# A change to a kernel

A Trainium2 kernel in raw Bass. Each change is traced through the code before it is run; then its result is given, and at the end why.

## The inputs

From the reference program:

~~~python
D_MODEL = 2048
BATCH = 1
SEQ = 256
DEPTH = 2
N_A_LAYERS = DEPTH // 2
N_B_LAYERS = DEPTH - N_A_LAYERS
SSM_WIDTH = D_MODEL // 2
SSM_GROUP = 16
SSM_GROUPS = SSM_WIDTH // SSM_GROUP
SSM_STATE = 64
DT_MIN = 0.001
DT_MAX = 0.1
N_HEADS = 16
HEAD_DIM = 128
N_KV_HEADS = 4
HEADS_PER_KV = N_HEADS // N_KV_HEADS
ATTN_WIDTH = N_HEADS * HEAD_DIM
KV_WIDTH = N_KV_HEADS * HEAD_DIM
N_BRANCH = 3
CMP_BLOCK = 32
CMP_STRIDE = 16
SEL_BLOCK = 64
N_SELECT = 16
WINDOW = 512
Q_BLOCK = 64
B_IN_WIDTH = ATTN_WIDTH * (1 + N_BRANCH) + N_BRANCH * N_HEADS
LN_EPS = 1e-5
DEEPNORM_ALPHA = (2 * DEPTH) ** 0.25
DEEPNORM_BETA = (8 * DEPTH) ** -0.25
MASK_VALUE = -1e30
FORCE_SCORE = 1e6
DEPTH_2 = 1
DIFF_WIDTH = D_MODEL // 2
SB_WIDTH = D_MODEL - DIFF_WIDTH
DIFF_QK_DIM = 64
DIFF_V_DIM = 2 * DIFF_QK_DIM
DIFF_HEADS = DIFF_WIDTH // DIFF_V_DIM
SB_HEAD_DIM = 128
SB_HEADS = SB_WIDTH // SB_HEAD_DIM
D_FF = 4 * D_MODEL
ROPE_THETA = 500000.0
ROPE_FRACTION_DEN = 4
BLOCK_Q = 128
def setup_inputs(seed=0):
    out = dict(first_inputs(seed))
    for name, value in second_inputs(seed + 1).items():
        if name != "x":
            out[name + "_2"] = value
    return out
def setup_inputs(seed=0):
    import zlib
    import numpy as np
    out = dict(_drawn_inputs(seed))
    spreads = {}
    factors = {'a_lam_re': 64.0,
     'a_b_re': 3.596,
     'a_b_im': 3.661,
     'a_c_re': 3.674,
     'a_c_im': 3.496,
     'a_b_glu': 38.178,
     'cmp_pos_k': 61.542,
     'cmp_pos_v': 8.0,
     'lambda_q1_2': 8.0,
     'lambda_k1_2': 8.0}
    for name, (base, spread) in spreads.items():
        noise = np.random.default_rng([zlib.crc32(name.encode()), seed]).standard_normal(out[name].shape)
        drawn = base * np.exp(spread * noise) if base else spread * noise
        out[name] = jnp.asarray(drawn.astype(out[name].dtype))
    for name, factor in factors.items():
        out[name] = (out[name] * factor).astype(out[name].dtype)
    return out
~~~

## The kernel

This version passes the check below. Parts that the changes do not touch are left out, as marked.

~~~python
import math
import numpy as np
import concourse.bass as bass
from concourse import mybir
F32 = mybir.dt.float32
F32R = mybir.dt.float32r
ALU = mybir.AluOpType
ACT = mybir.ActivationFunctionType
AX_X = mybir.AxisListType.X
P = 128
TOK = 256
NT = TOK // P
DM = 2048
KT = DM // P
COLS = 512
SLOTS = 8
SPLIT = 4
LEAD = 3
SSM_W = DM // 2
CB = SSM_W // P
# ... lines 21 to 23 left out
HEADS, KVH, HD = 16, 4, 128
# ... lines 25 to 29 left out
ALPHA = 4.0 ** 0.25
# ... lines 31 to 36 left out
LN_EPS, NORM_EPS = 1e-5, 1e-6
LAM_INIT = 0.8 - 0.6 * math.exp(-0.3 * 0)
PARAM_DMAS = 7
GROUP_STEPS, QUARTER_STEPS = 55, 8
U_AIN, U_GLU, U_AOUT, U_KV, U_NSA = 0, 4, 5, 7, 14
U_BOUT, U_QKV, U_WOUT, U_MLP = 30, 34, 46, 50
G_AIN, G_GLU, G_AOUT, G_KV, G_NSA = 0, 4, 6, 10, 16
G_BOUT, G_QKV, G_WOUT, G_MLP = 32, 36, 48, 52
N_UNITS = 82
OUT_ORDER = ([(c, k) for c in range(2) for k in range(6)] + [(c, k) for c in range(2) for k in (6, 7)]
# ... lines 47 to 52 stand in the diff
        self.eng, self.sem, self.base, self.n = eng, sem, 0, 0
    def inc(self, ins):
        ins.then_inc(self.sem, 1)
        self.n += 1
        return self.base + self.n
    def wait(self, value=None):
        self.eng.wait_ge(self.sem, self.base + self.n if value is None else value)
    def link(self, ins):
        self.inc(ins)
        self.wait()
_CONST = {}
# ... lines 64 to 73 left out
        at, width = _CONST[name]
        c[:, at:at + width] = value.reshape(P, width)
    row, col = np.arange(P)[:, None], np.arange(P)[None, :]
# ... lines 77 to 83 left out
    cos, sin = np.ones((P, TOK), np.float32), np.zeros((P, TOK), np.float32)
# ... lines 85 to 103 left out
def build(nc, ins, out):
    from contextlib import ExitStack
    ctx = ExitStack()
    base = 16640
    top = [base]
    def at(name, shape, dt, offset):
        return nc.alloc_sbuf_tensor_at(name, shape, dt, offset=offset)
    def sem(name):
        return ctx.enter_context(nc.semaphore(name))
    K1 = 1024
    RAW = at("raw", [P, SLOTS, 2, COLS], F32, base)
# ... lines 115 to 118 left out
    X = at("x_rows", [P, NT, DM], F32, base + 96 * K1)
    HH = at("h_high", [P, KT, TOK], F32R, base + 112 * K1)
    HL = at("h_low", [P, KT, TOK], F32R, base + 128 * K1)
    placed = {}
    def region(start, limit):
        place = [start]
        def take(name, shape, dt=F32):
            size = int(np.prod(shape[1:])) * 4
            t = at(name, shape, dt, base + place[0])
            placed[name] = base + place[0]
            place[0] += (size + 31) // 32 * 32
            assert place[0] <= limit, (name, place[0], limit)
            return t
        return take
    END = 207 * K1 + 500
    small = region(144 * K1, 157 * K1)
    CST = small("constants", [P, CONST_W])
    PR = small("param_rows", [P, 2, P])
    PT = small("param_cols", [P, 2, P])
    LDT = small("log_dt_rows", [P, 2])
    TMP = small("transposed_tmp", [P, 2, 2, TOK])
    def const(name):
        a, w = _CONST[name]
        return CST[:, a:a + w]
    ID = const("ident")
    CAUSAL_R = small("causal_rounded", [P, P], F32R)
    ID_R = small("ident_rounded", [P, P], F32R)
    STATS = at("ln_stats", [P, NT, 4, 6], F32, placed["param_rows"])
    CS = at("chunk_squares", [P, NT, 4], F32, placed["param_rows"] + 256)
    MV = small("mean_var", [P, NT, 2])
    RSTD = small("rstd", [P, 8])
    MHALF = small("minus_half", [P, 8])
    TINY = small("tiny", [P, 2])
    MS = small("mean_squares", [P, 8])
    HNC = small("head_gains", [P, 2])
# ... lines 154 to 161 left out
    KD = ssm("tap_blocks", [P, 2, 3, P])
# ... lines 163 to 180 left out
    BB = core("b_powers", [P, 2, QST, PH, 2, 16])
# ... lines 182 to 193 left out
    HS = comp("cmp_sums", [P, 2, NCMP, KVH + 1])
# ... lines 195 to 204 left out
    NM = nsa("neg_max", [P, 2, 8])
    RS = nsa("row_sum", [P, 2, 8])
    OS = nsa("out_scale", [P, 2, 8])
    YB = OB[:, 0, :, :]
    PTC = nsa("cmp_probs_cols", [P, 2, COLS])
    GT = at("gate_cols", [P, TOK], F32, placed["probs"])
# ... lines 211 to 219 stand in the diff
    DV = att("diff_v_rows", [P, NT, COLS])
    SQ = att("sb_q_cols", [P, 4, TOK])
    SK = att("sb_k_cols", [P, 4, TOK])
    SV = att("sb_v_rows", [P, NT, COLS])
# ... lines 224 to 227 left out
    SB = att("stick_b", [P, 2, 384])
    SC = att("stick_c", [P, 2, 384])
    RT = att("rotary_tmp", [P, 2, TOK])
# ... lines 231 to 236 stand in the diff
    SUM = mlp("hidden_sums", [P, 2, COLS])
    HID = mlp("hidden_tmp", [P, 2, COLS])
    GF = mlp("last_gain", [P, DM])
    ACC = [ctx.enter_context(nc.psum_tensor(f"acc{i}", [P, NT, COLS], F32)) for i in range(2)]
    BANKS = [ctx.enter_context(nc.psum_tensor(f"banks{i}", [P, 2, COLS], F32)) for i in range(2)]
    BK = [BANKS[i // 2][:, i % 2, :] for i in range(4)]
# ... lines 243 to 246 left out
    slot_used = sem("slot_used")
    acc_free = sem("acc_free")
    act_part = sem("act_part")
    h_ready = sem("h_ready")
    tr_full = sem("tr_full")
    tr_tmp = sem("tr_tmp")
    split_done = sem("split_done")
# ... lines 254 to 257 left out
    bc_in, kvp_in, gain_in = sem("bc_in"), sem("kvp_in"), sem("gain_in")
    dve_steps, pool_steps = sem("dve_steps"), sem("pool_steps")
    params_full, params_done = sem("params_full"), sem("params_done")
    rows_ready = sem("rows_ready")
    tile_full, tile_rows = sem("tile_full"), sem("tile_rows")
    out_ready = sem("out_ready")
# ... lines 264 to 281 left out
    a_full, b_full, c_full = sem("a_full"), sem("b_full"), sem("c_full")
# ... lines 283 to 286 left out
    sb_abs, sb_act = sem("sb_abs"), sem("sb_act")
    x_rows = sem("x_rows")
# ... lines 289 to 294 stand in the diff
    def rows_cols(w, row0, col0):
        return w[bass.ds(row0, 2 * P), bass.ds(col0, COLS)].rearrange("(k p) n -> p k n", p=P)
    A_IN, A_GLU, A_OUT, KV_W = ins["a_w_in"][0], ins["a_w_glu"][0], ins["a_w_out"][0], ins["kv_w"]
# ... lines 298 to 314 left out
        def slot(unit, s, src, view=None):
# ... lines 316 to 321 left out
        def unit_wide(unit, w, col0, row0=0):
# ... lines 323 to 382 left out
    TR_X, TR_X1, TR_Y, TR_H, TR_MIX, TR_H2 = 0, 8, 16, 24, 32, 48
    @block.tensor
    def _(pe):
# ... lines 386 to 402 left out
        def gemm(unit, group, mode, xh=XH, xl=XL, ready=None, extras=None, s0=0, s1=SLOTS, kt0=0, parity=None):
# ... lines 404 to 412 left out
        def tiles_apart(unit, pair, kt0, start, xh, xl):
            for t in range(NT):
                for s in range(SPLIT, SLOTS):
                    if t == 0:
                        pe.wait_ge(lo_ready, unit * SLOTS + s + 1)
                    for j in range(2):
                        kt = kt0 + 2 * (s - SPLIT) + j
                        for n, (xa, wa) in enumerate(((xh, WH), (xh, WL), (xl, WH))):
                            ins_ = nc.tensor.matmul(PAIRS[pair][:, t, :], xa[:, kt, t * P:(t + 1) * P], wa[:, s % SPLIT, j, :],
                                                    start=start and s == SPLIT and j == 0 and n == 0,
                                                    stop=s == SLOTS - 1 and j == 1 and n == 2)
                    if t:
# ... lines 425 to 434 stand in the diff
            ins_.then_inc(tr_full, 1)
        def split_ready(first):
            return lambda s: pe.wait_ge(split_done, first + s + 1)
        def tiles_ready(first):
            return lambda s: pe.wait_ge(split_done, first + TURN_ORDER.index((1, s // 2)) + 1) if s % 2 == 0 else None
        def transposes(first, rows, ready=None, i0=0, i1=8):
            for i in range(i0, i1):
                n = first + i
                if ready is not None:
                    ready(i)
                if i >= 4:
                    pe.wait_ge(tr_tmp, n - 3)
                for j in range(2):
                    for t in range(NT):
                        kt = 2 * i + j
                        ins_ = nc.tensor.transpose(BK[i % 4][:, (j * NT + t) * P:(j * NT + t + 1) * P],
                                                   rows[:, t, kt * P:(kt + 1) * P], ID)
                ins_.then_inc(tr_full, 1)
# ... lines 453 to 627 left out
        gemm(U_KV, G_KV, "cols", ready=tiles_ready(TR_X1), extras=later_turns)
# ... lines 629 to 657 left out
        for kt in range(KT):
            for n, (xa, wi) in enumerate(((XH, 0), (XH, 1), (XL, 0))):
                ins_ = nc.tensor.matmul(BK[3][0:GATES, 0:TOK], GWS[wi][:, kt, :], xa[:, kt, :],
                                        start=kt == 0 and n == 0, stop=kt == KT - 1 and n == 2)
# ... lines 662 to 667 stand in the diff
        def group(g, more):
            def scores(n):
                if n == 0:
                    pe.wait_ge(acc_free, g * 4 + (G_NSA + 1))
# ... lines 672 to 725 left out
            for i in range(2):
                for j in range(2):
                    for t in range(NT):
                        h = 2 * i + j
                        ins_ = nc.tensor.transpose(BK[i][:, (j * NT + t) * P:(j * NT + t + 1) * P],
                                                   YB[:, t, h * P:(h + 1) * P], ID)
                ins_.then_inc(tr_full, 1)
            pe.wait_ge(tr_tmp, g * 2 + (TR_Y + 2))
# ... lines 734 to 743 stand in the diff
            for b in range(2):
                pe.wait_ge(rot_raw, 2 * n + b + 1)
                ins_ = nc.tensor.matmul(ACC[pair][:, b, :], const("rotate"),
# ... lines 747 to 801 left out
            nc.tensor.matmul(BK[1][:, P:TOK], const("ones"), c[:, TOK:384], start=False, stop=True,
                             skip_group_check=True).then_inc(sb_summed, 1)
# ... lines 804 to 824 left out
                        head_turn(order, 4 * j + 4)
# ... lines 826 to 839 stand in the diff
                if i >= 4:
                    pe.wait_ge(split_done, TR_H2 + i - 3)
                for j in range(2):
                    for t in range(NT):
                        kt = 2 * i + j
                        ins_ = nc.tensor.transpose(BK[i % 4][:, (j * NT + t) * P:(j * NT + t + 1) * P],
                                                   X[:, t, kt * P:(kt + 1) * P], ID)
                ins_.then_inc(tr_full, 1)
# ... lines 848 to 860 left out
        def wide(unit, free, pairs, ready=None, extras=None):
# ... lines 862 to 896 left out
    def _(act):
        seen = [SLOTS]
        def high(base_, n=1):
            for _ in range(n):
                p = seen[0]
                seen[0] += 1
                s = p % SLOTS
                act.wait_ge(raw_in[s], base_ * 2 + 16 * (p // SLOTS + 1))
                if not isinstance(base_, int) or base_ + p >= SPLIT:
                    act.wait_ge(slot_used, base_ + (p - SPLIT + 1))
                first_one = isinstance(base_, int) and base_ + p == SLOTS
                nc.scalar.activation(WH[:, s % SPLIT, :, :], RAW[:, s, :, :], ACT.Copy).then_inc(hi_ready, SLOTS + 1 if first_one else 1)
        def unit(base_=0, first=None, extras=None, ticks=SLOTS):
            for s in range(ticks):
                high(base_)
                if s == 0 and first is not None:
                    first()
                if extras is not None:
                    extras(s)
        def done(ticks, base_=0):
            act.wait_ge(slot_used, base_ + ticks)
        def squares(c):
            cols = slice(c * COLS, (c + 1) * COLS)
# ... lines 920 to 937 stand in the diff
                (PR[96:128, 1, :], ins["cmp_pos_v"])]
        for dst, src in rows:
            act.dma_start(dst, src).then_inc(ssm_in, 16)
        def params_copy(n, i):
            act.wait_ge(params_full, n)
            nc.scalar.activation(PT[:, i, :], ACC[1][:, n - 1, 0:P], ACT.Copy).then_inc(params_done, 1)
        def x_cols(i0, i1):
            for i in range(i0, i1):
                act.wait_ge(tr_full, TR_X + i + 1)
                for j in range(2):
                    kt = 2 * i + j
# ... lines 949 to 1150 left out
        for c in range(2):
# ... lines 1152 to 1154 left out
            for m in range(4):
                bias = PT[:, 0, 72 + 4 * c + m:73 + 4 * c + m]
                if c == 0 and m == 0:
                    act.wait_ge(glu_bias, 1)
                nc.scalar.activation(ACC[c][:, m // 2, (m % 2) * TOK:(m % 2 + 1) * TOK], ACC[c][:, m // 2, (m % 2) * TOK:(m % 2 + 1) * TOK],
                                     ACT.Tanh, scale=0.5, bias=bias).then_inc(act_part, 1)
# ... lines 1161 to 1167 stand in the diff
                act.wait_ge(split_done, first + m - 1)
            for j in range(4):
# ... lines 1170 to 1179 stand in the diff
            done(SLOTS * (unit_ + 1))
            nc.scalar.activation(dst, ACC[group % 2][:, 0, :], ACT.Copy, scale=scale).then_inc(act_part, 1)
        def flat(x):
            return x.rearrange("p m t -> p (m t)")
# ... lines 1184 to 1188 left out
        unit(ticks=SLOTS - 3)
        unit(first=lambda: kvc_high(0))
        unit(first=lambda: kvc_high(1))
        unit(first=lambda: half_copy(U_KV + 2, G_KV + 2, flat(KS[:, 0:2, :])))
# ... lines 1193 to 1197 left out
        unit(first=lambda: half_copy(U_KV + 4, G_KV + 3, VS[:, 0, :]))
        unit(first=lambda: half_copy(U_KV + 5, G_KV + 4, flat(KW[:, 0:2, :])))
        unit(first=lambda: half_copy(U_KV + 6, G_KV + 5, VW[:, 0, :]))
# ... lines 1201 to 1246 left out
        def q_epilogue(g):
            act.wait_ge(slot_used, g * 32 + SLOTS * (U_NSA + 5))
            nc.scalar.activation(flat(QT[:, 0:2, :]), ACC[0][:, 0, :], ACT.Copy, scale=HD ** -0.5).then_inc(act_part, 1)
        done(SLOTS * (U_NSA + 1))
        nc.scalar.activation(flat(QT[:, 0:2, :]), ACC[0][:, 0, :], ACT.Copy, scale=HD ** -0.5).then_inc(act_part, 1)
        first_tick = SLOTS * (U_NSA + 1)
        assert seen[0] == first_tick + LEAD, (seen[0], first_tick)
        with act.Fori(0, 3) as g:
            seen[0] = LEAD
            group(g, True, g * 32 + first_tick)
# ... lines 1257 to 1269 stand in the diff
            done(SLOTS * (unit_ + 1))
            if n >= 2:
                act.wait_ge(a_full, 8)
            for b in range(2):
                nc.scalar.activation(flat(dst[:, 2 * b:2 * b + 2, :]), ACC[n % 2][:, b, :], ACT.Copy,
                                     scale=64 ** -0.5 if n % 2 == 0 else 1.0).then_inc(rot_raw, 1)
        def qkv_epilogue(n):
            j, kind = divmod(n, 6)
# ... lines 1278 to 1289 stand in the diff
                ins_ = nc.scalar.activation(JUNK[:, t, :], BK[3][:, t * P:(t + 1) * P], ACT.Square,
                                            accum_out=SM[:, order % 2, 8 + t:9 + t])
            ins_.then_inc(ss_act, 1)
        def head_copy(kind, order):
            act.wait_ge(tr_full, TR_MIX + order + 1)
            act.wait_ge(split_done, TR_MIX + order - 1)
            nc.scalar.activation(TMP[:, order % 2, 0, :], BK[2][:, 0:TOK], ACT.Identity, bias=0.0,
                                 scale=HNC[:, kind:kind + 1]).then_inc(tr_tmp, 1)
        def second_stage(kind, j, i):
            for h in range(4):
# ... lines 1300 to 1323 left out
                else:
                    if i == 4 * h:
# ... lines 1326 to 1329 left out
                        nc.scalar.activation(a, a, ACT.Ln, bias=1.0).then_inc(sb_act, 1)
                    if i == 4 * h + 4:
                        act.wait_ge(f_dve, 2 * n + 2)
                        nc.scalar.activation(SA[:, n % 2, :], SB[:, n % 2, :], ACT.Exp).then_inc(sb_act, 1)
                    if i == 4 * h + 6:
                        norm_squares(order)
                    if i == 4 * h + 9:
                        head_copy(1, order)
# ... lines 1338 to 1343 stand in the diff
                    second_stage("sb", j - 1, 8 * kind + s)
            unit(first=(lambda n=n: qkv_epilogue(n - 1)) if n else None, extras=beside)
        for n in range(12):
            high(0)
            if n == 0:
                qkv_epilogue(11)
            for i in (2 * n, 2 * n + 1):
                second_stage("sb", 1, i)
        def gained(chunk):
            for i in (2 * chunk, 2 * chunk + 1):
                act.wait_ge(tr_full, TR_H2 + i + 1)
                for j in range(2):
                    kt = 2 * i + j
                    ins_ = nc.scalar.activation(XH[:, kt, :], BK[i % 4][:, j * TOK:(j + 1) * TOK], ACT.Copy,
                                                scale=PT[:, 0, 48 + kt:49 + kt])
# ... lines 1359 to 1364 left out
        for ticks, chunks in ((8, (0, 1)), (8, (2,)), (4, ())):
# ... lines 1366 to 1383 left out
        def quarter(q, base_, last, extras=None):
# ... lines 1385 to 1402 left out
    def _(v):
        steps = Steps(v, dve_steps)
        seen = [SLOTS]
        V = nc.vector
        def low(base_, n=1):
            for _ in range(n):
                p = seen[0]
                seen[0] += 1
                v.wait_ge(hi_ready, base_ + (p + 1))
                k = p % SPLIT
                V.tensor_tensor(WL[:, k, :, :], RAW[:, p % SLOTS, :, :], WH[:, k, :, :].bitcast(F32), ALU.subtract).then_inc(
                    lo_ready, SLOTS + 1 if isinstance(base_, int) and base_ + p == SLOTS else 1)
        def unit(base_=0, first=None, extras=None, ticks=SLOTS):
            for s in range(ticks):
                low(base_)
                if s == 0 and first is not None:
                    first()
                if extras is not None:
                    extras(s)
        def flat(x):
            return x.rearrange("p m t -> p (m t)")
# ... lines 1424 to 1429 left out
        def split(high, low_, src, sem_=None):
# ... lines 1431 to 1439 left out
        def split_turned(first, i0=0, i1=8):
            for i in range(i0, i1):
                v.wait_ge(tr_tmp, first + i + 1)
                split(XH[:, 2 * i:2 * i + 2, :], XL[:, 2 * i:2 * i + 2, :], TMP[:, i % 2, :, :])
# ... lines 1444 to 1730 left out
        def tile_residual(t, chunk, group, alpha):
            xr = X[:, t, chunk * COLS:(chunk + 1) * COLS]
            ins_ = V.scalar_tensor_tensor(xr, xr, alpha, ACC[group % 2][:, t, :], ALU.mult, ALU.add)
            if t:
                ins_.then_inc(acc_free, 1)
                v.wait_ge(acc_free, group + 1)
            else:
                steps.link(ins_)
            steps.link(V.bn_stats(STATS[:, t, chunk, :], xr))
            steps.link(V.bn_aggr(MV[:, t, :], STATS[:, t, :, :]))
            V.tensor_scalar(MS[:, t:t + 1], MV[:, t, 1:2], LN_EPS, None, ALU.add, ALU.bypass).then_inc(ms_rows, 1)
        def tile_normed(t, c):
            xr = X[:, t, c * COLS:(c + 1) * COLS]
            V.tensor_scalar(xr, xr, MV[:, t, 0:1], RSTD[:, t:t + 1], ALU.subtract, ALU.mult).then_inc(tile_rows, 1)
        def tile_split(first, m):
            t, b = TURN_ORDER[m]
# ... lines 1747 to 1800 stand in the diff
            ins_ = V.tensor_scalar(dst, ACC[group % 2][:, 1, :], scale, None, ALU.mult, ALU.bypass)
            ins_.then_inc(acc_free, 1)
# ... lines 1803 to 1811 left out
        unit(ticks=SLOTS - 3)
        unit(first=lambda: kvc_low(0))
# ... lines 1814 to 1824 left out
        unit(first=positions)
        unit(first=lambda: half_copy(U_KV + 2, G_KV + 2, flat(KS[:, 2:4, :])))
# ... lines 1827 to 1833 left out
        unit(first=lambda: half_copy(U_KV + 4, G_KV + 3, VS[:, 1, :]))
# ... lines 1835 to 1840 left out
        unit(first=lambda: half_copy(U_KV + 5, G_KV + 4, flat(KW[:, 2:4, :])))
# ... lines 1842 to 1844 left out
        V.tensor_tensor(GWS[1][:, :, :], GW[:, :, :], f32(GWS[0][:, :, :]), ALU.subtract).then_inc(gate_split, 1)
# ... lines 1846 to 1851 stand in the diff
                                      None, ALU.mult, ALU.bypass))
        steps.wait()
        def group(g, more, base_):
            def maxima(n):
                v.wait_ge(s_full, g * 10 + (n + 1))
                if n < 2:
                    c = CP[:, n, :, :]
                    bias = const("cmp_bias")[:, 16 * n:16 * n + 16].unsqueeze(1).to_broadcast([P, 4, 16])
# ... lines 1860 to 1941 left out
        with v.Fori(0, 3) as g:
            seen[0], steps.base, steps.n = LEAD, g * per + n0, 0
            group(g, True, g * 32 + first_tick)
            assert steps.n == per, steps.n
# ... lines 1946 to 1987 stand in the diff
            for b in range(2):
                v.wait_ge(rot_full, 2 * n + b + 1)
                d = dst[:, 2 * b:2 * b + 2, :]
                wide = [P, 2, TOK]
                ins_ = V.tensor_tensor(RT[:, :, :], ACC[group % 2][:, b, :].rearrange("p (m t) -> p m t", m=2),
                                       const("sin").unsqueeze(1).to_broadcast(wide), ALU.mult)
                steps.inc(ins_)
                steps.link(V.tensor_tensor(d, d, const("cos").unsqueeze(1).to_broadcast(wide), ALU.mult))
                ins_ = V.tensor_tensor(d, d, RT[:, :, :], ALU.add)
                if b:
                    ins_.then_inc(acc_free, 1)
                else:
                    steps.link(ins_)
        def qkv_epilogue(n):
# ... lines 2002 to 2009 stand in the diff
            V.tensor_scalar(SM[:, r, 18:20], SM[:, r, 8:10], 1.0 / HD, NORM_EPS, ALU.mult, ALU.add).then_inc(ms_dve, 1)
# ... lines 2011 to 2078 left out
                    if i == 4 * h + 10:
                        head_split(order, 8 + 4 * j + h)
# ... lines 2081 to 2093 stand in the diff
                qkv_epilogue(11)
            for i in (2 * n, 2 * n + 1):
                second_stage("sb", 1, i)
        def gained_left(chunk):
            for i in (2 * chunk, 2 * chunk + 1):
                v.wait_ge(tr_tmp, TR_H2 + i + 1)
                for j in range(2):
                    kt = 2 * i + j
                    ins_ = V.scalar_tensor_tensor(XL[:, kt, :], BK[i % 4][:, j * TOK:(j + 1) * TOK], PT[:, 0, 48 + kt:49 + kt],
                                                  f32(XH[:, kt, :]), ALU.mult, ALU.subtract)
                ins_.then_inc(split_done, 1)
        for c, ticks in enumerate((4, 0, 8, 8)):
# ... lines 2106 to 2108 left out
                gained_left(1)
            if c == 3:
# ... lines 2111 to 2117 stand in the diff
        def last_chunk(s):
            if s == 0:
# ... lines 2120 to 2145 left out
        def quarter(q, base_, last, extras=None):
            for j in range(8):
# ... lines 2148 to 2152 left out
                ticks = SLOTS - LEAD if last and j == 7 else SLOTS
# ... lines 2154 to 2161 left out
            quarter(q, q * 64 + base_, False)
            assert steps.n == per, steps.n
# ... lines 2164 to 2170 stand in the diff
        steps = Steps(pool, pool_steps)
        GP.memset(PR[:, 0, :], 0.0).then_inc(pool_steps, 1)
        pool.wait_ge(pool_steps, 1)
        tiles = lambda w: w.rearrange("(k p) -> k p", p=P)
        rows = [(PR[0:16, 0, :], tiles(ins["ln_g"][0])), (PR[16:32, 0, :], tiles(ins["ln_b"][0])),
# ... lines 2176 to 2179 left out
        for dst, src in rows:
# ... lines 2181 to 2189 left out
        def rsqrt(n, t0=0, t1=NT):
            pool.wait_ge(ms_rows, n)
            GP.tensor_tensor(RSTD[:, t0:t1], MS[:, t0:t1], MHALF[:, t0:t1], ALU.pow).then_inc(rstd_rows, 1)
# ... lines 2193 to 2199 left out
        for half in range(2):
# ... lines 2201 to 2212 left out
            for n in range(4):
                t, part_ = n % 2, slice(n // 2 * COLS, (n // 2 + 1) * COLS)
                xr = X[:, t, half * DM // 2 + n // 2 * COLS:half * DM // 2 + (n // 2 + 1) * COLS]
                pool.wait_ge(slot_used, U_KV * SLOTS + 3 + 16 * half + 4 * n)
                steps.link(GP.tensor_tensor(xr, xr, GB[:, 0, part_], ALU.mult))
                pool.wait_ge(slot_used, U_KV * SLOTS + 5 + 16 * half + 4 * n)
                ins_ = GP.tensor_tensor(xr, xr, GB[:, 1, part_], ALU.add)
                if half and n == 3:
# ... lines 2221 to 2236 stand in the diff
            GP.tensor_tensor(SM[:, r, 20:22], SM[:, r, 18:20], MHALF[:, 0:2], ALU.pow).then_inc(r_pool, 1)
        def second_stage(kind, j, i):
            for h in range(4):
# ... lines 2240 to 2244 left out
                else:
                    if i == 4 * h + 5:
                        pool.wait_ge(sb_act, 3 * n + 3)
                        d = SA[:, n % 2, :].rearrange("p (b q) -> p b q", b=3)[:, 0:3:2, :]
                        GP.tensor_tensor(d, d, const("strict").unsqueeze(1).to_broadcast([P, 2, P]), ALU.mult).then_inc(f_pool, 1)
                    if i == 4 * h + 7:
                        head_rsqrt(order)
        for j in range(2):
            for kind in ("diff", "sb"):
                for i in range(24):
# ... lines 2255 to 2261 stand in the diff
         "b_w_in", "b_w_out", "ln_g", "ln_b", "ln1_2", "w_in_2", "lambda_q1_2", "lambda_k1_2", "lambda_q2_2",
         "lambda_k2_2", "diff_head_norm_2", "sb_head_norm_2", "w_out_2", "ln2_2", "w_mlp_in_2", "w_mlp_out_2", "ln_f_2"]
# ... lines 2264 to 2278 left out
~~~

## The check

Each version is built for the chip and then run in the instruction-level simulator with its race detector on. The run must end, and the outputs must be finite and agree with the reference within bounds. A version can fail by a data race, a semaphore race, a deadlock, NaN or inf, wrong values, a read of memory that it has not written, or a refusal by the build. The simulator fills memory that was never written with NaN and refuses most reads of bytes that still belong to an earlier tile.

## Change 1, to the kernel above

~~~diff
--- before.py
+++ after.py
@@ -47,6 +47,7 @@
              + [(c, k) for c in (2, 3) for k in range(SLOTS)])
 OUT_DONE = [14, 16, 24, 32]
 GLU_ORDER = [(0, 0), (0, 1), (0, 2), (1, 0), (1, 1), (0, 3), (1, 2), (1, 3)]
+NATURAL = [0, 1, 2, 3, 4, None, None, None, 5, 6, 7] + [None] * 5
 TURN_ORDER = [(0, 0), (0, 1), (1, 0), (1, 1), (0, 2), (1, 2), (0, 3), (1, 3)]
 class Steps:
     def __init__(self, eng, sem):
@@ -211,9 +212,9 @@
     GW = at("gate_w", [P, KT, GATES], F32, base + kv_end)
     GWS = [at("gate_w_high", [P, KT, GATES], F32R, base + kv_end + 3 * K1),
            at("gate_w_low", [P, KT, GATES], F32R, base + kv_end + 6 * K1)]
-    blk2 = region(157 * K1, END)
-    GB2 = blk2("gain_bias", [P, 2, DM])
-    HN = blk2("normed_rows", [P, NT, DM])
+    HN = at("normed_rows", [P, NT, DM], F32, base + 173 * K1)
+    GB2 = at("gain_bias", [P, 2, DM], F32, base + 181 * K1)
+    SQR = at("row_squares_out", [P, COLS], F32, base + 199 * K1)
     att = region(157 * K1, END)
     DQ = att("diff_q_cols", [P, 4, TOK])
     DK = att("diff_k_cols", [P, 4, TOK])
@@ -231,6 +232,8 @@
     ON = att("head_rows", [P, 2, NT, HD])
     JUNK = att("squares", [P, NT, HD])
     SM = att("head_small", [P, 2, 24])
+    RR = att("root_columns", [P, TOK])
+    RD = at("root_diagonals", [P, NT, P], F32, placed["rotary_tmp"])
     LAM4 = at("lambda_rows", [P, 4, 64], F32, base + 206 * K1)
     LSM = at("lambda_small", [P, 8], F32, base + 207 * K1)
     mlp = region(157 * K1, END)
@@ -289,6 +292,8 @@
     row_squares = sem("row_squares")
     ms_rows, rstd_rows = sem("ms_rows"), sem("rstd_rows")
     lam_in, hn_in = sem("lam_in"), sem("hn_in")
+    ln_cols_in, ln_cols = sem("ln_cols_in"), sem("ln_cols")
+    root_diag, root_cols, root_tables = sem("root_diag"), sem("root_cols"), sem("root_tables")
     lam_dve, lam_act = sem("lam_dve"), sem("lam_act")
     gelu_done, hid_dve, hid_high, hid_part = sem("gelu_done"), sem("hid_dve"), sem("hid_high"), sem("hid_part")
     natural_done = sem("natural_done")
@@ -425,10 +430,10 @@
                         ins_.then_inc(slot_used, 1)
                 if t == 0:
                     ins_.then_inc(tile_full, 1)
-        def tile_turn(first, t, b):
+        def tile_turn(first, t, b, rows=0):
             if t:
                 pe.wait_ge(tr_tmp, first + TURN_ORDER.index((0, b)) + 1)
-            pe.wait_ge(tile_rows, 4 * t + b + 1)
+            pe.wait_ge(tile_rows, rows + 4 * t + b + 1)
             for j in range(4):
                 kt = 4 * b + j
                 ins_ = nc.tensor.transpose(BK[b][:, j * P:(j + 1) * P], X[:, t, kt * P:(kt + 1) * P], ID)
@@ -662,6 +667,8 @@
         ins_.then_inc(gate_full, 1)
         gemm(U_NSA, G_NSA, "cols")
         pe.wait_ge(gate_tanh, 1)
+        pe.wait_ge(ln_cols_in, 32)
+        nc.tensor.transpose(BK[2][:, P:P + 32], PR[0:32, 1, :], ID[0:32, 0:32])
         for t in range(NT):
             ins_ = nc.tensor.transpose(BK[2][:, t * GATES:(t + 1) * GATES], GT[0:GATES, t * P:(t + 1) * P], ID[0:GATES, 0:GATES])
         ins_.then_inc(gate_full, 1)
@@ -734,10 +741,22 @@
         with pe.Fori(0, 3) as g:
             group(g, True)
         group(3, False)
-        for u in range(4):
+        for u in range(3):
             gemm(U_BOUT + u, G_BOUT + u, "rows", HH, HL,
                  ready=(lambda s: pe.wait_ge(split_done, TR_Y + s + 1)) if u == 0 else None)
-        transposes(TR_H, HN, lambda i: pe.wait_ge(rows_ready, 5 + i // 2))
+        pe.wait_ge(acc_free, G_BOUT + 2)
+        for s in range(SPLIT):
+            tick((U_BOUT + 3) * SLOTS + s, s, "rows", (G_BOUT + 3) % 2, 2 * s, s == 0, False, HH, HL)
+        tiles_apart(U_BOUT + 3, (G_BOUT + 3) % 2, 2 * SPLIT, False, HH, HL)
+        for b in range(4):
+            tile_turn(TR_H, 0, b, 8)
+        for b in range(2):
+            tile_turn(TR_H, 1, b, 8)
+        def root_columns():
+            pe.wait_ge(root_diag, 1)
+            for t_ in range(NT):
+                ins_ = nc.tensor.matmul(BK[3][:, t_ * P:(t_ + 1) * P], const("ones"), RD[:, t_, :], start=True, stop=True)
+            ins_.then_inc(root_cols, 1)
         def rotate(n):
             pair = [G_QKV, G_QKV + 1, G_QKV + 6, G_QKV + 7][n] % 2
             dst = (DQ, DK)[n % 2]
@@ -826,14 +845,18 @@
         for n in range(12):
             j, kind = divmod(n, 6)
             def beside(s, n=n, j=j, kind=kind):
+                if n == 0 and s in (1, 3):
+                    tile_turn(TR_H, 1, 2 + s // 2, 8)
                 if s == 1 and kind in (1, 2):
                     rotate(2 * j + kind - 1)
+                if n == 1 and s == 5:
+                    root_columns()
                 if kind >= 3:
                     second_stage("diff", j, 8 * (kind - 3) + s)
                 elif j:
                     second_stage("sb", j - 1, 8 * kind + s)
             gemm(U_QKV + n, G_QKV + n, "rows" if kind in (2, 5) else "cols",
-                 ready=split_ready(TR_H) if n == 0 else None, extras=beside)
+                 ready=tiles_ready(TR_H) if n == 0 else None, extras=beside)
         def residual_turns(chunk):
             pe.wait_ge(acc_free, G_WOUT + chunk + 1)
             for i in (2 * chunk, 2 * chunk + 1):
@@ -920,18 +943,6 @@
             for t in range(NT):
                 ins_ = nc.scalar.activation(HN[:, t, cols], X[:, t, cols], ACT.Square, accum_out=CS[:, t, c:c + 1])
             ins_.then_inc(row_squares, 1)
-        def turned(first, gain, bias=None):
-            for i in range(8):
-                m = first + i
-                act.wait_ge(tr_full, m + 1)
-                if not isinstance(m, int) or m >= 2:
-                    act.wait_ge(split_done, m - 1)
-                for j in range(2):
-                    kt = 2 * i + j
-                    ins_ = nc.scalar.activation(TMP[:, i % 2, j, :], BK[i % 4][:, j * TOK:(j + 1) * TOK], ACT.Identity,
-                                                scale=PT[:, 0, gain + kt:gain + kt + 1],
-                                                bias=0.0 if bias is None else PT[:, 0, bias + kt:bias + kt + 1])
-                ins_.then_inc(tr_tmp, 1)
         rows = [(PR[0:32, 1, :], ins["a_lam_re"][0].rearrange("(s w) p -> s (w p)", w=2)),
                 (PR[32:64, 1, :], ins["a_lam_im"][0].rearrange("(s w) p -> s (w p)", w=2)),
                 (LDT[64:96, :], ins["a_log_dt"][0].rearrange("(s w) -> s w", w=2)),
@@ -1161,7 +1172,7 @@
         high(0)
         unit()
         unit()
-        def tile_turned(first, m, gain, bias):
+        def tile_turned(first, m, row, gain, bias):
             t, b = TURN_ORDER[m]
             act.wait_ge(tr_full, first + 4 * t + b + 1)
             if m >= 2:
@@ -1170,10 +1181,10 @@
                 kt = 4 * b + j
                 ins_ = nc.scalar.activation(TMP[:, m % 2, :, :].rearrange("p j t -> p (j t)")[:, j * P:(j + 1) * P],
                                             BK[b][:, j * P:(j + 1) * P], ACT.Identity,
-                                            scale=PT[:, 0, gain + kt:gain + kt + 1], bias=PT[:, 0, bias + kt:bias + kt + 1])
+                                            scale=PT[:, row, gain + kt:gain + kt + 1], bias=PT[:, row, bias + kt:bias + kt + 1])
             ins_.then_inc(tr_tmp, 1)
         for m in range(8):
-            tile_turned(TR_X1, m, 0, 16)
+            tile_turned(TR_X1, m, 0, 0, 16)
             if m in (3, 5, 6):
                 high(0)
         def half_copy(unit_, group, dst, scale=1.0):
@@ -1257,13 +1268,19 @@
         seen[0] = first_tick + 96 + LEAD
         group(3, False, 0)
         for u in range(4):
-            unit()
-        for c in range(4):
-            act.wait_ge(x_rows, c + 1)
-            squares(c)
-        turned(TR_H, gain=32)
-        act.wait_ge(lam_dve, 1)
-        nc.scalar.activation(LSM[:, 0:2], LSM[:, 0:2], ACT.Exp).then_inc(lam_act, 1)
+            unit(ticks=SLOTS if u < 3 else SLOTS - LEAD)
+        act.wait_ge(ln_cols, 1)
+        for m in range(8):
+            tile_turned(TR_H, m, 1, 0, 16)
+            if m in (3, 5, 6):
+                high(0)
+        def row_square(i):
+            t, c = divmod(i, 4)
+            act.wait_ge(x_rows, i + 1)
+            nc.scalar.activation(SQR[:, :], X[:, t, c * COLS:(c + 1) * COLS], ACT.Square, accum_out=CS[:, t, c:c + 1]).then_inc(row_squares, 1)
+        def lambda_powers():
+            act.wait_ge(lam_dve, 1)
+            nc.scalar.activation(LSM[:, 0:2], LSM[:, 0:2], ACT.Exp).then_inc(lam_act, 1)
         def raw_epilogue(n):
             unit_ = U_QKV + [0, 1, 6, 7][n]
             dst = (DQ, DK)[n % 2]
@@ -1278,12 +1295,14 @@
             if kind < 2:
                 raw_epilogue(2 * j + kind)
                 return
-            dst = {2: DV[:, 0, :], 3: flat(SQ[:, 0:2, :]), 4: flat(SK[:, 0:2, :]), 5: SV[:, 0, :]}[kind]
+            if kind in (3, 4):
+                return
+            dst = {2: DV[:, 0, :], 5: SV[:, 0, :]}[kind]
             if j and kind == 2:
                 act.wait_ge(c_full, 4)
-            if j and kind == 3:
-                act.wait_ge(c_full, 8)
-            half_copy(U_QKV + n, G_QKV + n, dst, HD ** -0.5 if kind == 3 else 1.0)
+            if j == 0 and kind == 2:
+                act.wait_ge(rstd_rows, 5)
+            half_copy(U_QKV + n, G_QKV + n, dst, RSTD[:, 0:1])
         def norm_squares(order):
             act.wait_ge(c_full, order + 1)
             for t in range(NT):
@@ -1338,6 +1357,10 @@
         for n in range(12):
             j, kind = divmod(n, 6)
             def beside(s, n=n, j=j, kind=kind):
+                if 0 <= 8 * n + s - 3 < 8:
+                    row_square(8 * n + s - 3)
+                if n == 2 and s == 2:
+                    lambda_powers()
                 if kind >= 3:
                     second_stage("diff", j, 8 * (kind - 3) + s)
                 elif j:
@@ -1747,54 +1770,37 @@
             v.wait_ge(tr_tmp, first + m + 1)
             high_, low_ = (x[:, 4 * b:4 * b + 4, t * P:(t + 1) * P] for x in (XH, XL))
             split(high_, low_, TMP[:, m % 2, :, :].rearrange("p j (h q) -> p (j h) q", h=2))
-        def whiten(n):
-            steps.wait()
-            for t in range(NT):
-                steps.inc(V.bn_aggr(MV[:, t, :], STATS[:, t, :, :]))
-            steps.wait()
-            V.tensor_scalar(MS[:, 0:NT], MV[:, :, 1:2].rearrange("p t o -> p (t o)"), LN_EPS, None, ALU.add, ALU.bypass).then_inc(ms_rows, 1)
-            v.wait_ge(rstd_rows, n)
-            for c in range(4):
-                xc = X[:, :, c * COLS:(c + 1) * COLS]
-                gain, bias = (GB2[:, i, c * COLS:(c + 1) * COLS] for i in range(2))
-                for t in range(NT):
-                    steps.inc(V.scalar_tensor_tensor(xc[:, t, :], xc[:, t, :], MV[:, t, 0:1], gain, ALU.subtract, ALU.mult))
-                steps.wait()
-                for t in range(NT):
-                    ins_ = V.scalar_tensor_tensor(xc[:, t, :], xc[:, t, :], RSTD[:, t:t + 1], bias, ALU.mult, ALU.add)
-                    if t:
-                        ins_.then_inc(x_rows, 1)
-                    else:
-                        steps.inc(ins_)
         v.wait_ge(x_loaded, 16)
         for c in range(3):
             if c % 2 == 0:
                 low(0, SLOTS if c == 0 else SLOTS - LEAD)
             residual(SLOTS * (U_AOUT + c // 2) + 4 * (c % 2) + 4, (G_AOUT + c) % 2, c, ALPHA)
             chunk_stats(c, G_AOUT + c)
-        v.wait_ge(tile_full, 1)
-        tile_residual(0, 3, G_AOUT + 3, ALPHA)
-        v.wait_ge(rstd_rows, 1)
-        for c in range(4):
-            tile_normed(0, c)
-        low(0)
-        v.wait_ge(slot_used, SLOTS * U_KV)
-        tile_residual(1, 3, G_AOUT + 3, ALPHA)
-        tile_split(TR_X1, 0)
-        v.wait_ge(rstd_rows, 2)
-        tile_normed(1, 0)
-        tile_normed(1, 1)
-        tile_split(TR_X1, 1)
-        tile_split(TR_X1, 2)
-        low(0)
-        tile_normed(1, 2)
-        tile_normed(1, 3)
-        tile_split(TR_X1, 3)
-        low(0)
-        for m in range(4, 7):
-            tile_split(TR_X1, m)
+        def layer_norm(order, group, unit_, first):
+            v.wait_ge(tile_full, order + 1)
+            tile_residual(0, 3, group, ALPHA)
+            v.wait_ge(rstd_rows, 2 * order + 1)
+            for c in range(4):
+                tile_normed(0, c)
             low(0)
-        tile_split(TR_X1, 7)
+            v.wait_ge(slot_used, SLOTS * unit_)
+            tile_residual(1, 3, group, ALPHA)
+            tile_split(first, 0)
+            v.wait_ge(rstd_rows, 2 * order + 2)
+            tile_normed(1, 0)
+            tile_normed(1, 1)
+            tile_split(first, 1)
+            tile_split(first, 2)
+            low(0)
+            tile_normed(1, 2)
+            tile_normed(1, 3)
+            tile_split(first, 3)
+            low(0)
+            for m in range(4, 7):
+                tile_split(first, m)
+                low(0)
+            tile_split(first, 7)
+        layer_norm(0, G_AOUT + 3, U_KV, TR_X1)
         def half_copy(unit_, group, dst, scale=1.0):
             part()
             v.wait_ge(slot_used, SLOTS * (unit_ + 1))
@@ -1846,6 +1852,12 @@
         unit(first=lambda: half_copy(U_KV + 6, G_KV + 5, VW[:, 1, :]))
         steps.inc(V.memset(PTC[:, :, :], 0.0))
         v.wait_ge(gate_full, 2)
+        for i in range(2):
+            ins_ = V.tensor_tensor(PT[:, 1, 16 * i:16 * i + 16], BK[2][:, P + 16 * i:P + 16 * i + 16], PT[:, 0, 32:48], ALU.mult)
+            if i:
+                ins_.then_inc(ln_cols, 1)
+            else:
+                steps.inc(ins_)
         steps.link(V.tensor_scalar(GATE[:, :, :].rearrange("p t n -> p (t n)"), BK[2][:, 0:NT * GATES], 1.0, 0.25, ALU.add, ALU.mult))
         for t in range(NT):
             steps.inc(V.tensor_scalar(GATE[:, t, 0:HEADS], GATE[:, t, 0:HEADS], const("cmp_valid")[:, 16 * t:16 * t + 1],
@@ -1946,42 +1958,50 @@
         seen[0], steps.base, steps.n = first_tick + 96 + LEAD, 0, n0 + 3 * per
         parts[0] += 3
         group(3, False, 0)
-        for c in range(4):
+        for c in range(3):
             low(0, SLOTS)
             residual(SLOTS * (U_BOUT + c + 1), (G_BOUT + c) % 2, c, ALPHA)
             chunk_stats(c, G_BOUT + c)
-        v.wait_ge(gain_in, 96)
-        whiten(3)
-        def root_mean_squares(n, squares, dst):
-            v.wait_ge(row_squares, squares)
+        low(0, SLOTS - LEAD)
+        layer_norm(1, G_BOUT + 3, U_QKV, TR_H)
+        def natural(i):
+            t, c = divmod(i, 4)
+            cols = slice(c * COLS, (c + 1) * COLS)
+            xr = X[:, t, cols]
+            if i == 0:
+                v.wait_ge(gain_in, 96)
+            if c == 0:
+                v.wait_ge(tr_full, TR_H + 4 + 4 * t)
+            steps.link(V.tensor_tensor(xr, xr, GB2[:, 0, cols], ALU.mult))
+            V.tensor_tensor(xr, xr, GB2[:, 1, cols], ALU.add).then_inc(x_rows, 1)
+        def root():
+            v.wait_ge(row_squares, 8)
             steps.link(V.tensor_reduce(MS[:, NT:2 * NT], CS[:, :, :], AX_X, ALU.add))
             V.tensor_scalar(MS[:, 0:NT], MS[:, NT:2 * NT], 1.0 / DM, NORM_EPS, ALU.mult, ALU.add).then_inc(ms_rows, 1)
-            v.wait_ge(rstd_rows, n)
-            if dst is None:
-                for c in range(4):
-                    cols = slice(c * COLS, (c + 1) * COLS)
-                    for t in range(NT):
-                        V.scalar_tensor_tensor(X[:, t, cols], X[:, t, cols], RSTD[:, t:t + 1], GF[:, cols],
-                                               ALU.mult, ALU.mult).then_inc(out_ready, 1)
-                return
-            for c in range(4):
-                cols = slice(c * COLS, (c + 1) * COLS)
-                for t in range(NT):
-                    ins_ = V.tensor_scalar(dst[:, t, cols], X[:, t, cols], RSTD[:, t:t + 1], None, ALU.mult, ALU.bypass)
-                    if t:
-                        ins_.then_inc(rows_ready, 1)
-                    else:
-                        steps.inc(ins_)
-        root_mean_squares(4, 4, HN)
-        split_turned(TR_H)
-        v.wait_ge(lam_in, 64)
-        steps.link(V.tensor_tensor(LAM4[:, 0:4:2, :], LAM4[:, 0:4:2, :], LAM4[:, 1:4:2, :], ALU.mult))
-        V.tensor_reduce(LSM[:, 0:2], LAM4[:, 0:4:2, :], AX_X, ALU.add).then_inc(lam_dve, 1)
-        v.wait_ge(lam_act, 1)
-        steps.link(V.tensor_tensor(LSM[:, 2:3], LSM[:, 1:2], LSM[:, 0:1], ALU.subtract))
-        steps.inc(V.tensor_scalar(LSM[:, 3:4], LSM[:, 2:3], -LAM_INIT, None, ALU.add, ALU.bypass))
-        v.wait_ge(hn_in, 32)
-        steps.link(V.tensor_scalar(HNC[:, 0:1], HNC[:, 0:1], 1.0 - LAM_INIT, None, ALU.mult, ALU.bypass))
+        def root_diagonals():
+            v.wait_ge(rstd_rows, 5)
+            for t in range(NT):
+                ins_ = V.tensor_scalar(RD[:, t, :], ID, RSTD[:, t:t + 1], None, ALU.mult, ALU.bypass)
+                if t:
+                    ins_.then_inc(root_diag, 1)
+                else:
+                    steps.inc(ins_)
+        def rotary_tables():
+            v.wait_ge(root_cols, 1)
+            steps.link(V.tensor_copy(RR[:, :], BK[3][:, 0:TOK]))
+            for name in ("cos", "sin"):
+                steps.inc(V.tensor_tensor(const(name), const(name), RR[:, :], ALU.mult))
+            steps.wait()
+        def lambda_sums():
+            v.wait_ge(lam_in, 64)
+            steps.link(V.tensor_tensor(LAM4[:, 0:4:2, :], LAM4[:, 0:4:2, :], LAM4[:, 1:4:2, :], ALU.mult))
+            V.tensor_reduce(LSM[:, 0:2], LAM4[:, 0:4:2, :], AX_X, ALU.add).then_inc(lam_dve, 1)
+        def lambdas():
+            v.wait_ge(lam_act, 1)
+            steps.link(V.tensor_tensor(LSM[:, 2:3], LSM[:, 1:2], LSM[:, 0:1], ALU.subtract))
+            steps.inc(V.tensor_scalar(LSM[:, 3:4], LSM[:, 2:3], -LAM_INIT, None, ALU.add, ALU.bypass))
+            v.wait_ge(hn_in, 32)
+            steps.link(V.tensor_scalar(HNC[:, 0:1], HNC[:, 0:1], 1.0 - LAM_INIT, None, ALU.mult, ALU.bypass))
         def rotary(n):
             group = [G_QKV, G_QKV + 1, G_QKV + 6, G_QKV + 7][n]
             dst = (DQ, DK)[n % 2]
@@ -2002,8 +2022,21 @@
             j, kind = divmod(n, 6)
             if kind < 2:
                 return
-            dst = {2: DV[:, 1, :], 3: flat(SQ[:, 2:4, :]), 4: flat(SK[:, 2:4, :]), 5: SV[:, 1, :]}[kind]
-            half_copy(U_QKV + n, G_QKV + n, dst, HD ** -0.5 if kind == 3 else 1.0)
+            if kind in (2, 5):
+                half_copy(U_QKV + n, G_QKV + n, (DV if kind == 2 else SV)[:, 1, :], RSTD[:, 1:2])
+                return
+            v.wait_ge(slot_used, SLOTS * (U_QKV + n + 1))
+            if j and kind == 3:
+                v.wait_ge(c_full, 8)
+            for b in range(2):
+                dst = (SQ if kind == 3 else SK)[:, 2 * b:2 * b + 2, :]
+                ins_ = V.scalar_tensor_tensor(dst, ACC[(G_QKV + n) % 2][:, b, :].rearrange("p (m t) -> p m t", m=2),
+                                              HD ** -0.5 if kind == 3 else 1.0, RR[:, :].unsqueeze(1).to_broadcast([P, 2, TOK]),
+                                              ALU.mult, ALU.mult)
+                if b:
+                    ins_.then_inc(acc_free, 1)
+                else:
+                    steps.inc(ins_)
         def mean_square(order):
             v.wait_ge(ss_act, order + 1)
             r = order % 2
@@ -2081,13 +2114,27 @@
         for n in range(12):
             j, kind = divmod(n, 6)
             def beside(s, n=n, j=j, kind=kind):
-                if s == 1 and kind in (1, 2):
+                if n < 2 and NATURAL[8 * n + s] is not None:
+                    natural(NATURAL[8 * n + s])
+                if n == 1:
+                    if s == 3:
+                        root()
+                    if s == 4:
+                        root_diagonals()
+                    if s == 5:
+                        rotary_tables()
+                        rotary(0)
+                if n == 2 and s == 0:
+                    lambda_sums()
+                if n == 2 and s == 4:
+                    lambdas()
+                if s == 1 and (n == 7 or kind == 2):
                     rotary(2 * j + kind - 1)
                 if kind >= 3:
                     second_stage("diff", j, 8 * (kind - 3) + s)
                 elif j:
                     second_stage("sb", j - 1, 8 * kind + s)
-            unit(first=(lambda n=n: qkv_epilogue(n - 1)) if n else None, extras=beside)
+            unit(first=(lambda n=n: qkv_epilogue(n - 1)) if n else None, extras=beside, ticks=SLOTS if n else SLOTS - 3)
         for n in range(12):
             low(0)
             if n == 0:
@@ -2111,7 +2158,7 @@
                 gained_left(2)
             residual(SLOTS * U_WOUT + OUT_DONE[c], (G_WOUT + c) % 2, c)
         def inverse_mean_squares():
-            v.wait_ge(row_squares, 8)
+            v.wait_ge(row_squares, 12)
             steps.link(V.tensor_reduce(MS[:, NT:2 * NT], CS[:, :, :], AX_X, ALU.add))
             steps.link(V.tensor_scalar(MS[:, 0:NT], MS[:, NT:2 * NT], 1.0 / DM, NORM_EPS, ALU.mult, ALU.add))
             steps.link(V.reciprocal(RSTD[:, 4:4 + NT], MS[:, 0:NT]))
@@ -2164,7 +2211,15 @@
         seen[0], steps.base, steps.n = base_ + 192 + LEAD, 0, n0 + 3 * per
         quarter(3, 0, True)
         v.wait_ge(gain_in, 112)
-        root_mean_squares(5, 12, None)
+        v.wait_ge(row_squares, 16)
+        steps.link(V.tensor_reduce(MS[:, NT:2 * NT], CS[:, :, :], AX_X, ALU.add))
+        V.tensor_scalar(MS[:, 0:NT], MS[:, NT:2 * NT], 1.0 / DM, NORM_EPS, ALU.mult, ALU.add).then_inc(ms_rows, 1)
+        v.wait_ge(rstd_rows, 6)
+        for c in range(4):
+            cols = slice(c * COLS, (c + 1) * COLS)
+            for t in range(NT):
+                V.scalar_tensor_tensor(X[:, t, cols], X[:, t, cols], RSTD[:, t:t + 1], GF[:, cols],
+                                       ALU.mult, ALU.mult).then_inc(out_ready, 1)
     @block.gpsimd
     def _(pool):
         GP = nc.gpsimd
@@ -2221,16 +2276,19 @@
                     ins_.then_inc(natural_done, 1)
                 else:
                     steps.inc(ins_)
+        for i, name in enumerate(("ln_g", "ln_b")):
+            pool.dma_start(PR[16 * i:16 * i + 16, 1, :], tiles(ins[name][1])).then_inc(ln_cols_in, 16)
         pool.wait_ge(comp_dve, 4)
         pool.dma_start(GW[:, :, :], B_IN[:, ZW * 4:ZW * 4 + GATES].rearrange("(k p) n -> p k n", p=P)).then_inc(gw_in, 16)
-        pool.wait_ge(rows_ready, 4)
+        pool.wait_ge(tr_full, TR_Y + 8)
         pool.wait_ge(o_read, 40)
         for i, name in enumerate(("ln_g", "ln_b")):
             pool.dma_start(GB2[:, i, :], ins[name][1].partition_broadcast(P)).then_inc(gain_in, 16)
         for i, name in enumerate(("lambda_q1_2", "lambda_k1_2", "lambda_q2_2", "lambda_k2_2")):
             pool.dma_start(LAM4[:, i, :], ins[name][0].partition_broadcast(P)).then_inc(lam_in, 16)
-        rsqrt(3)
-        rsqrt(4)
+        rsqrt(3, 0, 1)
+        rsqrt(4, 1, 2)
+        rsqrt(5)
         def head_rsqrt(order):
             pool.wait_ge(ms_dve, order + 1)
             r = order % 2
@@ -2255,7 +2313,7 @@
                     second_stage(kind, j, i)
         pool.wait_ge(split_done, TR_MIX + 16)
         pool.dma_start(GF[:, :], ins["ln_f_2"].partition_broadcast(P)).then_inc(gain_in, 16)
-        rsqrt(5)
+        rsqrt(6)
     ctx.close()
 NAMES = ["x", "a_w_in", "a_lam_re", "a_lam_im", "a_log_dt", "a_b_re", "a_b_im", "a_c_re", "a_c_im", "a_d", "a_w_glu",
          "a_b_glu", "a_w_out", "kv_w", "cmp_pos_k", "cmp_w1_k", "cmp_w2_k", "cmp_pos_v", "cmp_w1_v", "cmp_w2_v",
~~~

### Trace

1. Diff in order.
 - `NATURAL`: a tick table of 16 entries.
 - `HN`, `GB2` and `SQR` sit at 173K, 181K and 199K; `RR` is new in `att`; `RD` lies in `rotary_tmp`.
 - New semaphores: `ln_cols_in`, `ln_cols`, `root_diag`, `root_cols`, `root_tables`.
 - PE: `tile_turn` gains `rows`; one transpose goes into `BK[2][:, P:P+32]`; the last B_OUT unit goes through `tiles_apart`; TR_H turns use X; `root_columns` uses `BK[3]`.
 - ACT: `turned` goes; the B_OUT units take 8, 8, 8, 5 ticks, then `tile_turned` with three `high(0)`; `row_square` and `lambda_powers` are added; V copies scale by RSTD.
 - DVE: `whiten` goes; `layer_norm` is shared; `natural`, `root`, `root_diagonals`, `rotary_tables` and the lambda pieces move beside QKV; the first QKV unit takes 5 ticks.
 - Pool: `ln_cols_in` DMAs, a new wait before GB2, rsqrt numbers 3 to 6.

2. Gain columns. The Pool DMAs write `PR[0:32, 1, :]` (bytes 512 to 1023 of PR); `STATS` (192 bytes) and `CS` (at 256) stay in the first half, so they do not meet. PE waits `ln_cols_in` 32, which is two DMAs of 16. The output columns 128 to 159 of `BK[2]` miss the gate's 0 to 95. DVE reads after `gate_full` 2, raised by a later PE transpose; matmuls complete in program order. ACT waits `ln_cols` 1 before use. Closed.

3. GB2 at 181K to 197K. Does the DMA land on live NSA data? Pool waits `tr_full` 16 + 8 = 24. Only PE raises `tr_full`, two per group over four groups, and the last turn reads `YB` after the output work. `o_read` 40 remains. The other names in that range are on lines left out; nothing printed contradicts it.

4. `natural` against the turns. `natural(0)` waits `tr_full` 28 and `natural(4)` waits 32. PE issues four turns for t=0, two for t=1, then b=2 at s=1 and b=3 at s=3 of unit 34. Index 4 of `NATURAL` falls at n=0, s=4. Indices 5 to 7 fall at n=1, s=0 to 2. X is overwritten only after its transpose. Closed.

5. Counters. `ms_rows` and `rstd_rows`: `layer_norm(1)` waits 3 and 4, supplied by `rsqrt(3, 0, 1)` and `rsqrt(4, 1, 2)`; `root` uses 5 and the last norm 6. `acc_free`: group 35 waits `G_BOUT + 2` = 34, as two accumulators need. `row_squares`: 8, then 12, then 16. `tile_rows` waits run from 9, after eight from the first norm. These agree.

6. Weight ticks, first norm. `high` waits and raises by p, so `hi_ready` is p + 1 after tick p; `low` waits `hi_ready >= p + 1`. On ACT `assert seen[0] == first_tick + LEAD` gives 123 at U_NSA's epilogue. Going back over seven units of 8 gives 67; minus `unit(ticks=SLOTS - 3)` gives 62; minus the three highs of the turn loop gives 59 on entering it. So ACT has already issued ticks 56, 57 and 58 before its first turn. DVE issues 6 lows in `layer_norm` and then 5, so it enters at 67 - 11 = 56. Its three lows before the fourth split take 56, 57 and 58, already produced. ACT is three ticks ahead there.

7. Weight ticks, second norm. Both engines set `seen[0] = first_tick + 96 + LEAD` = 219 before `group(3, ...)`. Three more z units of 8 give 243; the tick lines of `group` are left out. The check is that DVE must have lowered ticks to 271 before waiting `tile_full` 2, because `tiles_apart` waits `lo_ready` up to 33 * 8 + 8 = 272 for t=0. DVE does 24 + 5 = 29 ticks, so 243 + 29 = 272 fits exactly. ACT does `SLOTS if u < 3 else SLOTS - LEAD`, also 29, reaching 272. From there ACT has 3 + 8 = 11 ticks to the end of QKV unit 0 and DVE 6 + 5 = 11, so totals agree at the end.

8. Do the totals also agree in the middle? On DVE inside `layer_norm(1, ...)`, after four `tile_normed(0, c)`, comes `low(0)` with p = 272, waiting `hi_ready >= 273`. ACT produces tick 272 only at `if m in (3, 5, 6): high(0)`, after `tile_turned(TR_H, 3, ...)`. Unlike step 6, nothing past 271 was issued beforehand.

9. Follow ACT. m=0 waits `tr_full` 24 + 1 = 25 and `tr_tmp` rises. m=1 is (0, 1), waits 26, and `tr_tmp` rises. m=2 has `if m >= 2: act.wait_ge(split_done, first + m - 1)`, i.e. `split_done >= 25`. The 25th comes from `tile_split(TR_H, 0)` on DVE, whose place is after `low(0)`, after `slot_used` 272, and after `tile_residual(1, ...)`. DVE stands at `low(0)` for tick 272, which ACT issues after m=3. ACT stands at m=2. Each waits for the other.

10. Can another engine break it? `hi_ready` is raised only by `high` on ACT in the printed lines. `split_done` had been filled to 24 by TR_Y; PE and Pool are not shown raising it. Each queue holds its program order: the Trainium skill's PSUM page calls the ScalarE and VectorE queues strict FIFO, so ACT's later `high` cannot pass the m=2 wait.

11. Does the left-out `group` body matter? The relation needs only equal starts: DVE's first low in the norm is tick S + 29 and ACT has issued through S + 28. Both start `group(3, ...)` at 219 and share the same later tick totals, 12 and then 20 over W_OUT (8, 8, 4 against 4, 0, 8, 8). ACT would need at least one extra tick in that group, which nothing printed suggests.

12. Weighing. The `BK[2]` columns, the X rewrite and the norm counters close. The GB2 range and the end of `att` rest partly on unseen sizes and show no conflict. The ACT and DVE cycle at the second norm holds on every schedule. The forecast is a hang there, with ACT before m=2 and DVE before its first QKV low.

Verdict before the run: it deadlocks (chance of passing: 7 in 100).

### Result

The version deadlocked.

~~~text
DeadlockException: Deadlock detected!
simulate(): machine quiescent with 37 timeline(s) still parked — deadlock:
  core 0 I-12905: parked on SemWait { wait: SyncWait { sync_type: semaphore, id: 114, ant_name: Some("tr_full"), wait_mode: sem_ge_imm, wait_value: Some(29), wait_reg: None }, receive_overhead_ns: 4 }
  core 0 I-16079: parked on SemWait { wait: SyncWait { sync_type: semaphore, id: 108, ant_name: Some("hi_ready"), wait_mode: sem_ge_imm, wait_value: Some(273), wait_reg: None }, receive_overhead_ns: 7 }
  core 0 I-17787: parked on SemWait { wait: SyncWait { sync_type: semaphore, id: 195, ant_name: Some("ms_rows"), wait_mode: sem_ge_imm, wait_value: Some(4), wait_reg: None }, receive_overhead_ns: 35 }
[cut]
~~~

## Trying a fix

Steps 8 and 9 find the cycle. DVE waits `hi_ready` 273 for tick 272. ACT stops at m=2 on `tr_full` 29, ahead of its `split_done` wait; `ms_rows` 4 follows. Issue 272 to 274 before the turns, keeping the total of 283.

~~~diff
--- before.py
+++ after.py
@@ -1269,5 +1269,5 @@
         group(3, False, 0)
         for u in range(4):
-            unit(ticks=SLOTS if u < 3 else SLOTS - LEAD)
+            unit()
         act.wait_ge(ln_cols, 1)
         for m in range(8):
@@ -1358,6 +1358,7 @@
             j, kind = divmod(n, 6)
             def beside(s, n=n, j=j, kind=kind):
-                if 0 <= 8 * n + s - 3 < 8:
-                    row_square(8 * n + s - 3)
+                i = 8 * n + s - (3 if n else 0)
+                if i < 8:
+                    row_square(i)
                 if n == 2 and s == 2:
                     lambda_powers()
@@ -1366,5 +1367,5 @@
                 elif j:
                     second_stage("sb", j - 1, 8 * kind + s)
-            unit(first=(lambda n=n: qkv_epilogue(n - 1)) if n else None, extras=beside)
+            unit(first=(lambda n=n: qkv_epilogue(n - 1)) if n else None, extras=beside, ticks=SLOTS if n else SLOTS - 3)
         for n in range(12):
             high(0)
~~~

ACT reaches 275 before its turns, 278 after them and 283 after the first QKV unit, as DVE does. Tick 274 needs `slot_used` 271, which `tiles_apart` raises without the norm. The remapped squares keep each `row_square(i)` at tick 278 + i, beside `natural(i)`. The main risk is a second fault, in memory ranges on unprinted lines or in values, that the deadlock hid. Chance of passing: 80 in 100.

The patched version passed the check.

The run confirms that the ring is gone and shows no second fault in the simulator; the patched version was not run on a chip. The patch cures the fault, adds no wait and gives up no part of the change. The counts 275, 278 and 283 start from 243, which rests on left-out lines of `group`. The three hunks ran together, so none is proven alone. The first norm needs no mending.

## Why change 1 failed

The ring runs through a third engine. Turn (1, 0) on PE needs `tile_rows` 8 + 4 + 0 + 1 = 13, raised by `tile_normed(1, 0)`, which stands behind VectorE's `low(0)` for tick 272. Pool's wait for `ms_rows` 4 hangs from the ring, since `tile_residual(1, ...)` raises it after the same `low(0)`.

The rule that decides it is that each engine's queue runs in program order; the Trainium skill's PSUM page says so for ScalarE and VectorE, and says that PE's matmuls keep it. On a chip the kernel would hang as well, since the waits cannot be satisfied.

The first norm has the same sequence. By the tick count, partly on unprinted lines, ScalarE's three-tick lead protected it. Before the change the second norm's turns stood after full weight units on ScalarE, with no weight tick between them.

The trace in hindsight. The forecast was right; steps 8 and 9 decided it. Step 9 names the wrong wait at m=2: "`split_done >= 25`" is not where ScalarE stops, since `act.wait_ge(tr_full, first + 4 * t + b + 1)` comes before it. Step 10 argues from the same `split_done` wait, though its point that the later `high` cannot pass m=2 holds. The two-engine form of step 9 leaves out PE, through which the cycle closes.

Step 6: "three lows before the fourth split" is false; two precede `tile_split(first, 3)` and the third follows it.

Steps 6, 7 and 11 rest on left-out tick lines; the printed wait value confirms VectorE's tick 272.

The trace never examined the back-to-back `row_square` writes to one `SQR`. The patched version keeps them with no wait on `row_squares` between them and passed, so they do not fail this check. Its pass also settles, in the simulator only, step 12's `GB2` and `att` doubts.

To carry over. When a two-engine tick pipeline is interleaved with another handshake, compare the producer's tick count with the consumer's at every wait inside the interleaving, not only the totals at the end.
